# A change to a kernel

A Trainium2 kernel in raw Bass. Each change is traced through the code before it is run; then its result is given, and at the end why.

## The inputs

From the reference program:

~~~python
D_MODEL = 1024
BATCH = 1
SEQ = 1024
DEPTH = 2
DEC_BATCH = 8
DEC_SEQ = 16
PAST_LEN = 1024
CHUNK = 64
A_HEADS = 8
A_KV_HEADS = 2
A_GROUP = A_HEADS // A_KV_HEADS
HEAD_DIM = 64
A_Q = A_HEADS * HEAD_DIM
A_KV = A_KV_HEADS * HEAD_DIM
WINDOW = 128
WIN_CHUNKS = WINDOW // CHUNK
ROPE_DIM = HEAD_DIM // 4
ROPE_THETA = 500000.0
CONV_CH = D_MODEL // 2
CONV_W = 31
M_HEADS = 4
M_WIDTH = D_MODEL
M_DIM = M_WIDTH // M_HEADS
QK_CONV_W = 4
D_FF = 4 * D_MODEL
EVEN_IN = A_Q + 2 * A_KV + 2 * CONV_CH
EVEN_MIX = A_Q + CONV_CH
ODD_IN = 4 * M_WIDTH + 2 * M_HEADS
N_EVEN = (DEPTH + 1) // 2
N_ODD = DEPTH // 2
EPS = 1e-6
kernel_name = 'hybrid_streaming_swa_conformer_mlstm_step'
~~~

The reference program's inputs, by name, type and shape:

~~~text
x_prompt: float32 [1, 1024, 1024]
x_sample: float32 [8, 16, 1024]
cache_swa_k: float32 [1, 8, 128, 2, 64]
cache_swa_v: float32 [1, 8, 128, 2, 64]
state_conv: float32 [1, 8, 30, 512]
state_qk_conv: float32 [1, 8, 3, 2048]
state_mlstm_C: float32 [1, 8, 4, 256, 256]
state_mlstm_n: float32 [1, 8, 4, 256]
state_mlstm_m: float32 [1, 8, 4]
norm_mix_g: float32 [2, 1024]
norm_ffn_g: float32 [2, 1024]
norm_out_g: float32 [1024]
w_in_even: float32 [1, 1024, 1792]
attn_sink: float32 [1, 8]
conv_w: float32 [1, 31, 512]
conv_b: float32 [1, 512]
conv_ln_g: float32 [1, 512]
conv_ln_b: float32 [1, 512]
w_out_even: float32 [1, 1024, 1024]
w_in_odd: float32 [1, 1024, 4104]
qk_conv_w: float32 [1, 4, 2048]
qk_conv_b: float32 [1, 2048]
gate_b_i: float32 [1, 4]
gate_b_f: float32 [1, 4]
mlstm_norm_g: float32 [1, 1024]
w_out_odd: float32 [1, 1024, 1024]
w_ff1: float32 [2, 1024, 4096]
w_ff2: float32 [2, 4096, 1024]
~~~

## The kernel

This version passes the check below. Parts that the changes do not touch are left out, as marked.

~~~python
import concourse.bass as bass
from concourse import mybir
from contextlib import ExitStack
F32 = mybir.dt.float32
F32R = mybir.dt.float32r
ALU = mybir.AluOpType
ACT = mybir.ActivationFunctionType
AX = mybir.AxisListType.X
P = 128
D = 1024
KT = D // P
TP = 1024
NB, TB = 8, 16
T = TP + NB * TB
NT = 3
TN = T // NT
EPS = 1e-6
NEG = -1e30
CH = 64
NCH = TP // CH
HD = 64
WIN = 128
# ... lines 23 to 25 left out
HIST = CW - 1
CT = 4
EXT = HIST + TP + NB * (HIST + TB)
MH = 4
MD = 256
MA = MD + 1
LC = 128
NLC = TP // LC
QW = 4
QH = QW - 1
QEXT = QH + TP + NB * (QH + TB)
FC = 8
FK = 4
U_IN0, U_OUT0, U_FF0 = 0, 14, 22
U_GATE = U_FF0 + FC * 8
U_HEAD = U_GATE + 1
# ... lines 42 to 45 left out
B_GATE = B_FF0 + FC * 12
B_HEAD = B_GATE + 1
B_OUT1 = B_HEAD + MH * 8
# ... lines 49 to 54 left out
C_LG = C_CB + CT
# ... lines 56 to 63 left out
NCOL = C_MH + MH * 16
K_ID, K_ONE, K_PERM, K_CAUS, K_BLK = range(5)
# ... lines 66 to 76 stand in the diff
        def sb(name, shape, dt=F32):
            return es.enter_context(nc.sbuf_tensor(name, shape, dt))
        def sem(name):
            return es.enter_context(nc.semaphore(name))
        cols = sb("cols", [P, NCOL])
        mats = sb("mats", [P, NK, P])
        head_par = sb("head_par", [P, NH])
        w_raw = sb("w_raw", [P, 2, D])
# ... lines 85 to 101 stand in the diff
                n = 1
                for s in shape:
                    n *= s
                v = buf[:, at[0]:at[0] + n]
                at[0] += n
                if len(shape) == 2:
                    v = v.rearrange("p (a b) -> p a b", a=shape[0])
                if len(shape) == 3:
                    v = v.rearrange("p (a b c) -> p a b c", a=shape[0], b=shape[1])
                return v
            return take
        take = carve(mid)
# ... lines 114 to 116 left out
        take = carve(low)
        ext = take(CT + 1, EXT)
        vT = take(T)
        take = carve(high)
# ... lines 121 to 124 left out
        take = carve(mid)
# ... lines 126 to 128 left out
        take = carve(mid)
# ... lines 130 to 135 left out
        nsink = take(5)
        st = take(2, 16)
# ... lines 138 to 162 stand in the diff
        wcb = take(MH, 16)
        wch = take(16)
        mend = take(16)
        ws8 = take(NB)
# ... lines 167 to 173 stand in the diff
        x_in = [sem(f"x_in{k}") for k in range(KT)]
        w_in = [sem(f"w_in{s}") for s in range(2)]
        w_taken, w_high, w_split = sem("w_taken"), sem("w_high"), sem("w_split")
        block_done, evicted = sem("block_done"), sem("evicted")
        sq_done, ssq_copy, ssq_done = sem("sq_done"), sem("ssq_copy"), sem("ssq_done")
        aux_done, aux_read, rsum_done, rbc_done = [sem(n) for n in ("aux_done", "aux_read", "rsum_done", "rbc_done")]
        hi_done, lo_done, hsq_done, h_done = [sem(n) for n in ("hi_done", "lo_done", "hsq_done", "h_done")]
        pads, sig_done, ext_done, conv_done, rope_done, v_in_place, kc_done, kv_out = [sem(n) for n in (
            "pads", "sig_done", "ext_done", "conv_done", "rope_done", "v_in_place", "kc_done", "kv_out")]
        conv_out = [sem(f"conv_state_out{j}") for j in range(CT)]
        ln_centred, ln_sq, ln_v, ln_rstd, ln_scaled, ln_y, ln_hi, ln_lo = [sem("ln_" + n) for n in (
            "centred", "sq", "var", "rstd", "scaled", "y", "hi", "lo")]
        q_staged, s_done, stat_done, m_done, p_done, t_done, pt_done, pe_step, pv_done, den_done, o_done, ot_done, \
            ahi_done, mixed = [sem("att_" + n) for n in (
                "staged", "scores", "stat", "max", "probs", "tr", "tr_copied", "step", "pv", "den", "out", "out_tr",
                "hi", "mixed")]
        spilled, gates_act, gate_rows, g_out = sem("spilled"), sem("gates_act"), sem("gate_rows"), sem("gate_out")
        par_in, head_set, qconv, qsilu, osig, vtr, vcp = [sem("m_" + n) for n in (
# ... lines 192 to 206 stand in the diff
        AX_R0, AX_KROPE, AX_V, AX_QROPE = 0, 3, 6, 12
        AX_LN = AX_QROPE + 4 * NT
# ... lines 209 to 214 left out
        def out3(b):
            s = 3 * (b % 2)
            return psum[:, s:s + 3, 0:TN]
        def by3(v):
            return v.rearrange("p (a b) -> p a b", a=NT)
        def gain(m, k):
            return cols[:, C_G + KT * m + k:C_G + KT * m + k + 1]
        def tok(i):
            return slice(i * TN, (i + 1) * TN)
# ... lines 224 to 238 left out
        def _(pool):
# ... lines 240 to 249 left out
            def single(u, used):
                split(u % 2, u // 2 + 1, u + 1, used)
# ... lines 252 to 263 left out
            single(U_GATE, B_GATE - 2)
# ... lines 265 to 289 stand in the diff
                    split(u % 2, i + (u // 2 + 1), 2 * i + (u + 1), 2 * i + (B_OUT1 + s + 1))
            ff(U_FF1, B_FF1)
        @block.tensor
        def _(pe):
            mm = nc.tensor.matmul
            tr = nc.tensor.transpose
# ... lines 296 to 304 left out
            def unit(s, units, b, free, ready=None):
                pe.wait_ge(w_split, units)
                if free is not None:
                    pe.wait_ge(evicted, free)
                for k in range(KT):
                    if ready is not None:
                        ready(k)
                    r = passes(s, k, k, b, a_hi, a_lo, k == 0, k == KT - 1)
                r.then_inc(block_done, 1)
# ... lines 314 to 380 left out
            def scores(c, p):
                if p == 0:
                    pe.wait_ge(q_staged, c + 1)
                if not (isinstance(c, int) and c == 0):
                    pe.wait_ge(p_done, 2 * c + p - 1)
                nb = blocks_of(c)
                for v in range(2):
                    r = mm(psum[:, p, 192 * v:192 * v + CH * nb], qs[:, v, 2 * p:2 * p + 2, :],
                           kT[:, bass.ds(CH * c - CH * (nb - 1), CH * nb)], start=True, stop=True)
                r.then_inc(s_done, 1)
# ... lines 391 to 476 left out
            with pe.Fori(0, 4) as i:
                for s in range(2):
                    unit(s, 2 * i + (U_OUT0 + s + 1), s, 2 * i + (B_OUT0 + s - 1))
            token_sums(AX_R1, 1)
# ... lines 481 to 486 stand in the diff
                                for i in range(min(4, NLC + 1 - 4 * g))])
# ... lines 488 to 574 stand in the diff
                u, b = U_OUT1 + j, B_OUT1 + j
                unit(u % 2, u + 1, b, b - 1, split_ready(3 * KT) if j == 0 else None)
# ... lines 577 to 580 left out
        def _(dve):
            V = nc.vector
            for counted in [h_done, mix_done, csu_done, mix_out, cp_out] + cs_out + qh_out:
                dve.sem_inc(counted, ONE)
            def rest(m, k, n, src=None, g=None):
                dve.wait_ge(hi_done, n)
                src = x[:, k, :] if src is None else src
                V.scalar_tensor_tensor(out=a_lo[:, k, :], in0=src, scalar=1.0 if m is None else gain(m, k),
                                       in1=a_hi[:, k, :].bitcast(F32), op0=ALU.mult, op1=ALU.subtract)\
                    .then_inc(lo_done, 1)
# ... lines 591 to 607 left out
            def project(b, dst):
                dve.wait_ge(block_done, b + 1)
                V.tensor_tensor(by3(dst), out3(b), by3(rbc[:, :]), ALU.mult).then_inc(evicted, 1)
# ... lines 611 to 651 left out
            def conv(j, first, last):
                src, dst = ext[:, j + 1, :], ext[:, j, :]
# ... lines 654 to 656 left out
                if first == 0:
# ... lines 658 to 667 left out
                    first = 1
# ... lines 669 to 701 left out
            for g in range(6):
                dve.wait_ge(aux_done, AX_V + g + 1)
                n, dst = (CH, v64[0:CH, 4 * g:4 * g + 4, :]) if g < 4 else (TB, v16[0:TB, 4 * g - 16:4 * g - 12, :])
# ... lines 705 to 779 left out
            def mixed_in(c, p):
                n = 2 * c + p
                dve.wait_ge(ot_done, n + 1)
                src = psum[:, 6 + p, P:2 * P].rearrange("p (j q) -> p j q", j=2)
# ... lines 784 to 825 left out
            def s_mixed(b, s, n):
                dve.wait_ge(ot_done, n + 1)
                at = slice(TP + TB * b, TP + TB * (b + 1))
                def src(h_):
                    return psum[h_, 6 + s, P + h_.start:P + h_.stop].rearrange("p (j q) -> p j q", j=4)
# ... lines 831 to 854 left out
            def row(ins):
# ... lines 856 to 861 stand in the diff
            row(V.memset(gp[R4, TP:T:TB], 0.0))
            V.memset(gd[R4, :], 0.0)
            V.memset(rows[:, :], 0.0)
            dve.wait_ge(block_done, B_GATE + 1)
            gsrc = out3(B_GATE)
            V.tensor_tensor(by3(gz)[0:64], gsrc[0:64], by3(rbc[:, :])[0:64], ALU.mult).then_inc(evicted, 1)
            dve.wait_ge(evicted, B_GATE + 1)
            row(V.tensor_scalar(gt[0:64, :], gz[0:64, :], cols[0:64, C_GB:C_GB + 1], None, ALU.add))
# ... lines 870 to 875 stand in the diff
            m0 = cols[R4, C_M0:C_M0 + NB]
            row(V.tensor_tensor(gz[R4, TP:T:TB], gg[R4, TP:T:TB], m0, ALU.max))
            row(V.tensor_copy(gd[R4, LC:TP:LC], gb[R4, LC - 1:TP - 1:LC]))
            row(V.memset(gd[R4, TP:T:TB], NEG))
# ... lines 880 to 885 stand in the diff
            row(V.tensor_copy(gp[R4, TP:T].rearrange("p (c t) -> p c t", t=TB),
                              m0.unsqueeze(2).to_broadcast([MH, NB, TB])))
            row(V.tensor_copy(gd[R4, 0:TP].rearrange("p (c t) -> p c t", t=LC),
# ... lines 889 to 914 left out
            row(V.tensor_scalar(rtc[:, :, Q_WS, :], rtc[:, :, Q_WS, :], MD ** -0.5, None, ALU.mult))
# ... lines 916 to 923 stand in the diff
                                1.0, None, ALU.mult).then_inc(head_set, 1)
                dve.wait_ge(head_set, 2 * h + 1)
                V.tensor_scalar(ws8[:, :], cols[:, C_BSEL:C_BSEL + NB], rth[:, NLC, Q_WS:Q_WS + 1], None, ALU.mult)\
# ... lines 927 to 935 stand in the diff
                    dve.wait_ge(block_done, 8 * h + (B_HEAD + j + 1))
                    dve.wait_ge(qh_in[i], 16 * h + 16)
                    dve.wait_ge(qh_out[(i + 2) % 4], 32 * h + (32 * (i >= 2) + ONE))
# ... lines 939 to 941 left out
                    V.tensor_tensor(sample(e[:, QH + TP:QEXT], QH, QH + TB), sample(z[:, 2, TP - 2 * TN:TN], 0, TB),
                                    sample(rbc[:, TP:T], 0, TB), ALU.mult).then_inc(evicted, 1)
                    dve.wait_ge(evicted, 8 * h + (B_HEAD + j + 1))
                    if i == 0:
                        dve.wait_ge(par_in, 16 * h + 16)
                    dst = mk[:, i, :] if i < 2 else mq[:, i - 2, :]
                    es_ = e[:, QH + TP:QEXT].rearrange("p (b w) -> p b w", w=QH + TB)
                    for r in range(QW):
                        w = head_par[:, H_W + QW * i + r:H_W + QW * i + r + 1]
                        for part, (o, a) in enumerate((
# ... lines 952 to 956 left out
                            else:
# ... lines 958 to 1029 stand in the diff
            for k in range(KT):
                rest(3, k, 4 * KT + k + 1)
# ... lines 1032 to 1038 left out
        def _(act):
            A = nc.scalar.activation
            dma = act.dma_start
            def high_part(m, k, src=None):
                src = x[:, k, :] if src is None else src
                A(a_hi[:, k, :], src, ACT.Copy, scale=1.0 if m is None else gain(m, k)).then_inc(hi_done, 1)
# ... lines 1045 to 1113 left out
            for i in range(NT):
                act.wait_ge(ln_scaled, i + 1)
                for j in range(CT):
                    A(ext[:, j, tok(i)], ext[:, j, tok(i)], ACT.Silu, bias=cols[:, C_LB + j:C_LB + j + 1],
                      scale=cols[:, C_LG + j:C_LG + j + 1]).then_inc(ln_y, 1)
# ... lines 1119 to 1172 left out
            A(gz[32:36, :], gt[32:36, :], ACT.Abs).then_inc(gact_own, 1)
            act.wait_ge(gact_own, 1)
            A(gz[32:36, :], gz[32:36, :], ACT.Exp, scale=-1.0).then_inc(gact_own, 1)
            act.wait_ge(gact_own, 2)
            A(gz[32:36, :], gz[32:36, :], ACT.Ln, bias=1.0).then_inc(gates_act, 1)
# ... lines 1178 to 1181 left out
                    r.then_inc(gates_act, 1)
# ... lines 1183 to 1189 stand in the diff
                    e = qext[:, i % 2, QH + TP:QEXT].rearrange("p (b w) -> p b w", w=QH + TB)
# ... lines 1191 to 1200 stand in the diff
                history(0)
# ... lines 1202 to 1207 stand in the diff
                    act.wait_ge(qh_in[i], 16 * h + 16)
                    e = qext[:, i % 2, :]
                    dma(t["qk_p"][h, i], e[:, TP:TP + QH]).then_inc(qh_out[i], 16)
# ... lines 1211 to 1213 left out
                    dst = mk[:, i, :] if i < 2 else mq[:, i - 2, :]
                    A(dst, dst, ACT.Silu).then_inc(qsilu, 1)
# ... lines 1216 to 1294 stand in the diff
            for k in range(KT):
                high_part(3, k)
# ... lines 1297 to 1299 left out
            for k in range(KT):
                act.wait_ge(y_done, k + 1)
                dma(t["y"][k], x[:, k, :]).then_inc(y_out, 16)
# ... lines 1303 to 1403 left out
def _put_back(r):
# ... lines 1405 to 1422 left out
    ks = r["k_s"].reshape(2, HD, NB, WIN).transpose(2, 3, 0, 1)[None]
# ... lines 1424 to 1443 left out
~~~

## The check

Each version is built for the chip and then run in the instruction-level simulator with its race detector on. The run must end, and the outputs must be finite and agree with the reference within bounds. A version can fail by a data race, a semaphore race, a deadlock, NaN or inf, wrong values, a read of memory that it has not written, or a refusal by the build. The simulator fills memory that was never written with NaN and refuses most reads of bytes that still belong to an earlier tile.

## Change 1, to the kernel above

~~~diff
--- before.py
+++ after.py
@@ -66,11 +66,20 @@
 NK = 5
 H_W, H_B, H_G, H_SEL = 0, 16, 20, 22
 NH = H_SEL + P
-NCS = 3
-CS_USES = [len(range(s, NB, NCS)) for s in range(NCS)]
+NCS = 4
+CS_USES = NB // NCS
+SEQ = list(range(NLC - 1)) + [NLC, NLC - 1]
+STREAMS = [[b] for b in range(NLC - 2)] + [[NLC - 2, NLC - 1], [], []]
+PIECES = [[0, 1], [2], [3], [4], [5], [6], [7], [8, 9], [10, 11]]
+PIECE_BANK, STREAM_BANK = 6, 7
+LAST_O = 4
+RELOADED = [[], [0, 1], [2, 3], [4, 5]]
+HT = 288
 ONE = 1
 NSINK = 2
 GATE_TO_EXP, GATE_ROWS = 20, 21
+LOW = 6 * EXT + T
+HIGH = (NLC + 1) * MA + 2 * QEXT + 2 * NB * P + 2 * MA + NCS * 2 * MA
 def build(nc, t):
     es = ExitStack()
     with es:
@@ -85,17 +94,19 @@
         w_hi = sb("w_hi", [P, 2, D], F32R)
         w_lo = sb("w_lo", [P, 2, D], F32R)
         a_hi = sb("a_hi", [P, KT, T], F32R)
-        a_lo = sb("a_lo", [P, KT, T], F32R)
-        low = sb("low", [P, KT * T])
+        with nc.sbuf_tensor("a_lo", [P, KT, T], F32R) as a_lo:
+            pass
+        back = sb("back", [P, KT, T])
+        low = sb("low", [P, LOW])
         rbc = sb("rbc", [P, T])
         mid = sb("mid", [P, 6784])
         with nc.sbuf_tensor("h_hi", [P, FK, T], F32R) as h_hi, nc.sbuf_tensor("h_lo", [P, FK, T], F32R) as h_lo:
             pass
-        high = sb("high", [P, 2 * FK * T])
+        high = sb("high", [P, HIGH])
         psum = es.enter_context(nc.psum_tensor("psum", [P, 8, 512], F32))
         ident = mats[:, K_ID, :]
         ones = mats[:, K_ONE, :]
-        x = low[:, :].rearrange("p (k t) -> p k t", k=KT)
+        x = low[:, 0:KT * T].rearrange("p (k t) -> p k t", k=KT)
         def carve(buf):
             at = [0]
             def take(*shape):
@@ -138,25 +149,27 @@
         lnsq = carve(mid)(CT, TN)
         take = carve(low)
         mq, mk, mo, mv = take(2, T), take(2, T), take(2, T), take(2, T)
+        ks = take(MD)
         take = carve(high)
         vaug = take(NLC + 1, MA)
         qext = take(2, QEXT)
         qx = take(2, NB, P)
         cst = take(2, MA)
         csl = take(NCS, 2 * MA)
+        high_end = sb("kwm", [P, 2, MD])
         take = carve(high)
         gz, gt, glf, gb, gg, gd, gm, gp = [take(T) for _ in range(8)]
         take = carve(mid)
         mix = take(2, T)
         mneg = take(T)
         rows = mix[:, 0, :]
-        ge = mix[:, 1, :]
         eM = take(2, P)
         sT = take(2, P)
         tB = take(2, MA + 1)
         num = take(2, MA + 1)
         kw = take(2, MD)
         hn = take(2, MD)
+        kwm = high_end
         rtc = take(NLC + 1, 4, MH)
         rth = take(NLC + 1, 4)
         wc16 = take(16)
@@ -167,7 +180,6 @@
         sm = take(2, 8)
         wd = take(MH * 16)
         junk = take(MD)
-        mixed_h = high[:, :].rearrange("p (k t) -> p k t", k=KT)
         Q_INT, Q_WS, Q_G, Q_EM = range(4)
         cols_in, mats_in, cs_tab_in, cache_in, hist_in = [sem(n) for n in (
             "cols_in", "mats_in", "cos_sin_in", "cache_in", "hist_in")]
@@ -192,15 +204,16 @@
             "par_in", "head_set", "conv", "silu", "ogate", "vtr", "vcopied")]
         qh_in = [sem(f"m_hist_in{i}") for i in range(4)]
         qh_out = [sem(f"m_hist_out{i}") for i in range(4)]
-        es_done, e_done, st_done, ktr, kw_done, ab_done, tb_done, num_done, c_done, cu_done, dn_done, ss_done, \
+        es_done, e_done, st_done, intra_done, kw_done, ab_done, tb_done, num_done, c_done, cu_done, dn_done, ss_done, \
             sc_own, sc_done, hn_done, ht_done, mix_done = [sem("m_" + n) for n in (
-                "scores", "decay", "gated", "ktr", "kw", "numer", "inter_scaled", "num", "delta", "state", "den",
+                "scores", "decay", "gated", "intra", "kw", "numer", "inter_scaled", "num", "delta", "state", "den",
                 "ss", "pow", "scale", "hn", "hT", "mix")]
         cs_in = [sem(f"m_cs_in{s}") for s in range(NCS)]
         cs_out = [sem(f"m_cs_out{s}") for s in range(NCS)]
         qx_done, kwm_done, csc_done, csu_done, cp_out, mix_out, mix_in = [sem("m_" + n) for n in (
             "qx", "kwm", "sample_delta", "sample_state", "prompt_out", "mix_out", "mix_in")]
         gact_own = sem("gates_act_own")
+        piece_done, piece_out = sem("piece_done"), sem("piece_out")
         mix_back = [sem(f"mix_back{h}") for h in range(MH)]
         y_done, y_out = sem("y_done"), sem("y_out")
         block = es.enter_context(nc.Block())
@@ -265,25 +278,32 @@
             single(U_HEAD, B_GATE)
             single(U_HEAD + 1, B_GATE + 1)
             pool.wait_ge(cols_in, 16)
-            with pool.Fori(0, MH) as h:
+            for j in (2, 3):
+                single(U_HEAD + j, B_HEAD + j - 1)
+            def head(h, last):
                 def head_unit(j):
                     u = U_HEAD + j
                     split(u % 2, 4 * h + (u // 2 + 1), 8 * h + (u + 1), 8 * h + (B_HEAD + j - 1))
-                for j in range(2, 8):
+                for j in range(4, 8):
                     head_unit(j)
-                for c in range(NLC + 1):
-                    s = c % 2
-                    pool.wait_ge(ss_done, 9 * h + (c + 1))
+                for p in range(NLC + 1):
+                    s = p % 2
+                    pool.wait_ge(ss_done, 9 * h + (p + 1))
                     nc.gpsimd.tensor_tensor(sm[:, s, 4:5], sm[:, s, 3:4], cols[:, C_POW:C_POW + 1], ALU.add)\
                         .then_inc(sc_own, 1)
-                    pool.wait_ge(sc_own, 18 * h + (2 * c + 1))
+                    pool.wait_ge(sc_own, 18 * h + (2 * p + 1))
                     nc.gpsimd.tensor_tensor(sm[:, s, 5:6], sm[:, s, 4:5], cols[:, C_POW + 1:C_POW + 2], ALU.pow)\
                         .then_inc(sc_own, 1)
-                    pool.wait_ge(sc_own, 18 * h + (2 * c + 2))
+                    pool.wait_ge(sc_own, 18 * h + (2 * p + 2))
                     nc.gpsimd.tensor_tensor(sm[:, s, 6:7], sm[:, s, 5:6], sm[:, s, 2:3], ALU.mult)\
                         .then_inc(sc_done, 1)
-                    if c in (4, 5):
-                        head_unit(c + 4)
+                    if p in (3, 4):
+                        head_unit(p + 5)
+                    if p in (7, 8) and not last:
+                        head_unit(p + 3)
+            with pool.Fori(0, MH - 1) as h:
+                head(h, False)
+            head(MH - 1, True)
             with pool.Fori(0, 3) as i:
                 for s in range(2):
                     u = U_OUT1 + 2 + s
@@ -481,6 +501,8 @@
             ff(U_FF0, B_FF0, KT)
             token_sums(AX_R2, 2)
             unit(0, U_GATE + 1, B_GATE, B_GATE - 1, split_ready(2 * KT))
+            for j in range(2):
+                unit((U_HEAD + j) % 2, U_HEAD + j + 1, B_HEAD + j, B_HEAD + j - 1)
             pe.wait_ge(gates_act, 4)
             for g in range(3):
                 aux(AX_GT + g, [(P, P * i, P * i + P, rows[:, P * (4 * g + i):P * (4 * g + i + 1)])
@@ -488,87 +510,131 @@
             pe.wait_ge(gate_rows, GATE_ROWS)
             aux(AX_WC, [(0, MH * 16, (ones[0:MH, :], wd[0:MH, :], True, True))])
             pe.wait_ge(aux_read, AX_R3)
-            with pe.Fori(0, MH) as h:
-                for j in range(8):
-                    u, b = U_HEAD + j, B_HEAD + j
-                    if j == 0:
-                        pe.wait_ge(mix_done, 9 * h + ONE)
-                        pe.wait_ge(csu_done, 8 * h + ONE)
-                    unit(u % 2, 8 * h + (u + 1), b, 8 * h + (b - 1))
-                for c in range(NLC + 1):
-                    if c >= 2:
-                        pe.wait_ge(vcp, 9 * h + (c - 1))
+            def head(h, last):
+                def turn(n, src):
+                    if n >= 2:
+                        pe.wait_ge(vcp, 10 * h + (n - 1))
                     for j in range(2):
-                        r = tr(psum[:, 6 + c % 2, P * j:P * j + P], mv[:, j, LC * c:LC * (c + 1)], ident)
+                        r = tr(psum[:, 6 + n % 2, P * j:P * j + P], src(j), ident)
                     r.then_inc(vtr, 1)
-                pe.wait_ge(evicted, 8 * h + (B_HEAD + 8))
-                pe.wait_ge(vcp, 9 * h + 9)
+                pe.wait_ge(mix_done, 9 * h + ONE)
+                pe.wait_ge(csu_done, 8 * h + ONE)
+                for j in range(2, 6):
+                    b = B_HEAD + j
+                    unit((U_HEAD + j) % 2, 8 * h + (U_HEAD + j + 1), b, 8 * h + (b - 1))
+                    if j == 2:
+                        pe.wait_ge(evicted, 8 * h + (B_HEAD + 2))
+                    for n in range(2 * j - 4, 2 * j - 2 + (j == 5)):
+                        turn(n, lambda i: mv[:, i, LC * n:LC * (n + 1)])
+                pe.wait_ge(qsilu, 4 * h + 2)
+                turn(NLC + 1, lambda i: mk[:, i, TP:T])
+                pe.wait_ge(evicted, 8 * h + (B_HEAD + 6))
+                pe.wait_ge(vcp, 10 * h + 10)
                 pe.wait_ge(qsilu, 4 * h + 4)
                 pe.wait_ge(par_in, 16 * h + 16)
-                def scores(c):
-                    s = c % 2
-                    if c >= 2:
-                        pe.wait_ge(st_done, 9 * h + (c - 1))
+                def piece(m):
+                    g, n = m // 6, m % 6
+                    if last and g:
+                        return
+                    i, e = n // 2, n % 2
+                    j = 6 + 2 * g + e
+                    s = (U_HEAD + j) % 2
+                    if i == 0:
+                        pe.wait_ge(w_split, 8 * h + (U_HEAD + j + 1))
+                    if g and n == 0:
+                        pe.wait_ge(evicted, 8 * h + (B_HEAD + 8))
+                    elif n == 5:
+                        pe.wait_ge(evicted, 8 * h + (B_HEAD + 7 + 2 * g))
+                    elif n > 0:
+                        pe.wait_ge(piece_out, 8 * h + (4 * g + n))
+                    for k in range(KT):
+                        for q, (w, a) in enumerate(((w_hi, a_hi), (w_hi, a_lo), (w_lo, a_hi))):
+                            r = mm(psum[:, PIECE_BANK, 0:TN], w[:, s, k * P:(k + 1) * P], a[:, k, tok(i)],
+                                   start=k == 0 and q == 0, stop=k == KT - 1 and q == 2)
+                    r.then_inc(piece_done if i < 2 else block_done, 1)
+                def scores(p):
+                    c, s = SEQ[p], p % 2
+                    if p >= 2:
+                        pe.wait_ge(st_done, 9 * h + (p - 1))
+                        pe.wait_ge(kw_done, 8 * h + (p - 1 if p < NLC else NLC - 1))
                     q = slice(LC * c, LC * (c + 1))
                     mm(psum[:, s, 0:P], head_par[0:MH, H_SEL:H_SEL + P], mneg[0:MH, q], start=True, stop=False)
                     mm(psum[:, s, 0:P], ident, mats[:, K_CAUS if c < NLC else K_BLK, :], start=False, stop=True)
                     for k in range(2):
                         r = mm(psum[:, s, P:2 * P], mk[:, k, q], mq[:, k, q], start=k == 0, stop=k == 1)
+                    if c < NLC:
+                        for k in range(2):
+                            r = tr(psum[:, s, 2 * P + P * k:3 * P + P * k], mk[:, k, q], ident)
                     r.then_inc(es_done, 1)
-                    if c >= 1:
-                        pe.wait_ge(kw_done, 8 * h + c)
+                def intra(p):
+                    pe.wait_ge(st_done, 9 * h + (p + 1))
+                    if p >= 1:
+                        pe.wait_ge(num_done, 9 * h + p)
+                    if p >= 2:
+                        pe.wait_ge(mix_done, 9 * h + (p - 1 + ONE))
+                    mm(psum[:, 2, 0:MA], sT[:, p % 2, :], vaug[:, SEQ[p], :], start=True, stop=True)\
+                        .then_inc(intra_done, 1)
+                def stream(b, c, first):
+                    s = b % NCS
+                    pe.wait_ge(cs_in[s], 16 * CS_USES * h + 16 * (b // NCS + 1))
                     for k in range(2):
-                        r = tr(psum[:, 6, P * k:P * k + P], mk[:, k, q], ident)
-                    r.then_inc(ktr, 1)
-                def intra(c):
-                    pe.wait_ge(st_done, 9 * h + (c + 1))
-                    if c >= 1:
-                        pe.wait_ge(num_done, 9 * h + c)
-                    return mm(psum[:, 2, 0:MA], sT[:, c % 2, :], vaug[:, c, :], start=True, stop=True)
-                def hidden_back(c):
-                    pe.wait_ge(hn_done, 9 * h + (c + 1))
-                    if c >= 1:
-                        pe.wait_ge(mix_done, 9 * h + (c + ONE))
-                    for k in range(2):
-                        r = tr(psum[:, 7, P * k:P * k + P], hn[:, c % 2, P * k:P * k + P], ident)
-                    r.then_inc(ht_done, 1)
-                scores(0)
-                for c in range(NLC):
-                    q = slice(LC * c, LC * (c + 1))
-                    scores(c + 1)
-                    intra(c)
-                    pe.wait_ge(cu_done, 9 * h + (c + 1))
-                    for k in range(2):
-                        r = mm(psum[:, 3, 0:MA], mq[:, k, q], cst[:, k, :], start=k == 0, stop=k == 1)
-                    r.then_inc(ab_done, 1)
-                    pe.wait_ge(kw_done, 8 * h + (c + 1))
-                    for k in range(2):
-                        r = mm(psum[:, 4 + k, 0:MA], kw[:, c % 2, P * k:P * k + P], vaug[:, c, :],
-                               start=True, stop=True)
-                    r.then_inc(c_done, 1)
-                    if c >= 1:
-                        hidden_back(c - 1)
-                intra(NLC)
-                pe.wait_ge(qx_done, h + 1)
-                pe.wait_ge(cu_done, 9 * h + 9)
-                for b in range(NB):
-                    s = b % NCS
-                    pe.wait_ge(cs_in[s], 16 * CS_USES[s] * h + 16 * (b // NCS + 1))
-                    for k in range(2):
-                        r = mm(psum[:, 3, 0:MA], qx[:, k, b, :], csl[:, s, MA * k:MA * (k + 1)],
+                        r = mm(psum[:, STREAM_BANK, 0:MA], qx[:, k, b, :], csl[:, s, MA * k:MA * (k + 1)],
                                start=b == 0 and k == 0, stop=b == NB - 1 and k == 1)
                     if b == NB - 1:
                         r.then_inc(ab_done, 1)
                     pe.wait_ge(kwm_done, 8 * h + (b + 1))
-                    if b >= 1:
+                    if first:
+                        pe.wait_ge(cu_done, 9 * h + (c + 2))
+                    else:
                         pe.wait_ge(csu_done, 8 * h + (b + ONE))
                     for k in range(2):
-                        r = mm(psum[:, 4 + k, 0:MA], kw[:, b % 2, P * k:P * k + P], vaug[:, NLC, :],
+                        r = mm(psum[:, 4 + k, 0:MA], kwm[:, b % 2, P * k:P * k + P], vaug[:, NLC, :],
                                start=True, stop=True)
                     r.then_inc(csc_done, 1)
-                    if b == 0:
-                        hidden_back(NLC - 1)
+                def hidden_back(p):
+                    pe.wait_ge(hn_done, 9 * h + (p + 1))
+                    if p >= 1:
+                        pe.wait_ge(mix_done, 9 * h + (p + ONE))
+                    pe.wait_ge(num_done, 9 * h + min(p + 2, NLC + 1))
+                    pe.wait_ge(tb_done, 9 * h + min(p + 2, NLC + 1))
+                    for k in range(2):
+                        r = tr(psum[:, 2 + k, HT:HT + P], hn[:, p % 2, P * k:P * k + P], ident)
+                    r.then_inc(ht_done, 1)
+                scores(0)
+                pe.wait_ge(qx_done, h + 1)
+                for p in range(NLC + 1):
+                    c = SEQ[p]
+                    q = slice(LC * c, LC * (c + 1))
+                    if p < NLC:
+                        scores(p + 1)
+                    piece(PIECES[p][0])
+                    intra(p)
+                    if c < NLC:
+                        pe.wait_ge(cu_done, 9 * h + (c + 1))
+                        if p >= 1:
+                            pe.wait_ge(tb_done, 9 * h + p)
+                        for k in range(2):
+                            r = mm(psum[:, 3, 0:MA], mq[:, k, q], cst[:, k, :], start=k == 0, stop=k == 1)
+                        r.then_inc(ab_done, 1)
+                        pe.wait_ge(kw_done, 8 * h + (c + 1))
+                        if c >= 1:
+                            pe.wait_ge(csu_done, 8 * h + (min(c + (c == NLC - 1), NB) + ONE))
+                        for k in range(2):
+                            r = mm(psum[:, 4 + k, 0:MA], kw[:, c % 2, P * k:P * k + P], vaug[:, c, :],
+                                   start=True, stop=True)
+                        r.then_inc(c_done, 1)
+                    if p < NLC:
+                        for m in PIECES[p][1:]:
+                            piece(m)
+                    for b in STREAMS[p]:
+                        stream(b, c, b == STREAMS[p][0])
+                    if p >= 1:
+                        hidden_back(p - 1)
+                piece(PIECES[NLC][1])
                 hidden_back(NLC)
+            with pe.Fori(0, MH - 1) as h:
+                head(h, False)
+            head(MH - 1, True)
             pe.wait_ge(mix_done, 9 * MH + ONE)
             pe.wait_ge(csu_done, 8 * MH + ONE)
             for j in range(8):
@@ -856,6 +922,9 @@
                 rowc[0] += 1
                 ins.then_inc(gate_rows, 1)
                 dve.wait_ge(gate_rows, rowc[0])
+            def first_values(j):
+                dve.wait_ge(spilled, 16 * KT)
+                project(B_HEAD + j, mv[:, j, :])
             R4 = slice(0, MH)
             row(V.memset(gp[R4, :], 1.0))
             row(V.memset(gp[R4, 0:TP:LC], 0.0))
@@ -870,6 +939,7 @@
             row(V.tensor_scalar(gm[32:36, :], gt[32:36, :], 0.0, None, ALU.min))
             dve.wait_ge(gates_act, 1)
             row(V.tensor_tensor(glf[R4, :], gm[32:36, :], gz[32:36, :], ALU.subtract))
+            first_values(0)
             row(V.tensor_tensor_scan(gb[R4, :], gp[R4, :], glf[R4, :], 0.0, ALU.mult, ALU.add))
             row(V.tensor_tensor(gg[R4, :], gt[R4, :], gb[R4, :], ALU.subtract))
             row(V.tensor_copy(gz[R4, :], gg[R4, :]))
@@ -880,6 +950,7 @@
             row(V.tensor_tensor_scan(gm[R4, :], gd[R4, :], gz[R4, :], 0.0, ALU.add, ALU.max))
             V.tensor_tensor(mend[R4, 0:8], gb[R4, LC - 1:TP:LC], gm[R4, LC - 1:TP:LC], ALU.add)
             row(V.tensor_tensor(mend[R4, 8:16], gb[R4, TP + TB - 1:T:TB], gm[R4, TP + TB - 1:T:TB], ALU.add))
+            first_values(1)
             row(V.memset(gp[R4, 0:LC], 0.0))
             row(V.tensor_copy(gp[R4, LC:TP].rearrange("p (c t) -> p c t", t=LC),
                               mend[R4, 0:7].unsqueeze(2).to_broadcast([MH, NLC - 1, LC])))
@@ -916,8 +987,8 @@
             V.memset(qext[:, :, 0:QH], 0.0)
             V.memset(vaug[:, :, MD:MA], 1.0)
             row(V.memset(qx[:, :, :, :], 0.0))
-            dve.wait_ge(spilled, 16 * KT)
-            with dve.Fori(0, MH) as h:
+            def head(h, last):
+                dve.wait_ge(mix_done, 9 * h + ONE)
                 V.tensor_scalar(rth[:, :, :], rtc[:, :, :, bass.ds(h, 1)].rearrange("p c q o -> p c (q o)"),
                                 1.0, None, ALU.mult)
                 V.tensor_scalar(wch[:, :], wcb[:, bass.ds(h, 1), :].rearrange("p o i -> p (o i)"),
@@ -927,9 +998,6 @@
                     .then_inc(head_set, 1)
                 dve.wait_ge(cp_out, 16 * h + ONE)
                 V.memset(cst[:, :, :], 0.0).then_inc(cu_done, 1)
-                def leave(j, dst):
-                    dve.wait_ge(block_done, 8 * h + (B_HEAD + j + 1))
-                    V.tensor_tensor(by3(dst), out3(B_HEAD + j), by3(rbc[:, :]), ALU.mult).then_inc(evicted, 1)
                 def qk_ext(j):
                     i, s = j - 2, j % 2
                     e, z = qext[:, s, :], out3(B_HEAD + j)
@@ -958,72 +1026,97 @@
                                 dve.wait_ge(qconv, 32 * h + (8 * i + 2 * r + part - 1))
                                 V.scalar_tensor_tensor(out=o, in0=a, scalar=w, in1=o, op0=ALU.mult, op1=ALU.add)\
                                     .then_inc(qconv, 1)
-                leave(0, mv[:, 0, :])
-                leave(1, mv[:, 1, :])
                 for j in range(2, 6):
                     qk_ext(j)
-                leave(6, mo[:, 0, :])
-                leave(7, mo[:, 1, :])
                 dve.wait_ge(qsilu, 4 * h + 4)
                 for b in range(NB):
                     r = V.tensor_copy(qx[:, :, b, TB * b:TB * (b + 1)], mq[:, :, TP + TB * b:TP + TB * (b + 1)])
                 r.then_inc(qx_done, 1)
-                dve.wait_ge(osig, 2 * h + 2)
                 dve.wait_ge(mix_out, 16 * h + ONE)
-                def gated(c):
-                    s = c % 2
-                    dve.wait_ge(e_done, 9 * h + (c + 1))
+                def piece(m):
+                    g, n = m // 6, m % 6
+                    if last and g:
+                        return
+                    i, e = n // 2, n % 2
+                    if i < 2:
+                        dve.wait_ge(piece_done, 8 * h + (4 * g + n + 1))
+                    else:
+                        dve.wait_ge(block_done, 8 * h + (B_HEAD + 7 + 2 * g + e))
+                    if g and n == 0:
+                        dve.wait_ge(vcp, 10 * h + 9)
+                    V.tensor_tensor((mo, mv)[g][:, e, tok(i)], psum[:, PIECE_BANK, 0:TN], rbc[:, tok(i)], ALU.mult)\
+                        .then_inc(piece_out if i < 2 else evicted, 1)
+                def gated(p):
+                    s = p % 2
+                    dve.wait_ge(e_done, 9 * h + (p + 1))
+                    if SEQ[p] < NLC:
+                        dve.wait_ge(kw_done, 8 * h + (SEQ[p] + 1))
                     V.scalar_tensor_tensor(out=sT[:, s, :], in0=psum[:, s, P:2 * P], scalar=MD ** -0.5,
                                            in1=eM[:, s, :], op0=ALU.mult, op1=ALU.mult).then_inc(st_done, 1)
-                def numerator(c):
-                    s = c % 2
-                    dve.wait_ge(tb_done, 9 * h + (c + 1))
+                def numerator(p):
+                    s = p % 2
+                    dve.wait_ge(intra_done, 9 * h + (p + 1))
+                    dve.wait_ge(tb_done, 9 * h + (p + 1))
                     V.tensor_tensor(num[:, s, 0:MA], psum[:, 2, 0:MA], tB[:, s, 0:MA], ALU.add).then_inc(num_done, 1)
-                    dve.wait_ge(num_done, 9 * h + (c + 1))
+                    dve.wait_ge(num_done, 9 * h + (p + 1))
                     den = num[:, s, MD:MA]
                     V.scalar_tensor_tensor(out=sm[:, s, 0:1], in0=den, scalar=-1.0, in1=den, op0=ALU.mult,
                                            op1=ALU.max).then_inc(dn_done, 1)
-                    dve.wait_ge(dn_done, 27 * h + (3 * c + 1))
-                    V.tensor_scalar(sm[:, s, 1:2], sm[:, s, 0:1], rth[:, c, Q_EM:Q_EM + 1], None, ALU.max)\
+                    dve.wait_ge(dn_done, 27 * h + (3 * p + 1))
+                    V.tensor_scalar(sm[:, s, 1:2], sm[:, s, 0:1], rth[:, SEQ[p], Q_EM:Q_EM + 1], None, ALU.max)\
                         .then_inc(dn_done, 1)
-                    dve.wait_ge(dn_done, 27 * h + (3 * c + 2))
+                    dve.wait_ge(dn_done, 27 * h + (3 * p + 2))
                     V.reciprocal(sm[:, s, 2:3], sm[:, s, 1:2]).then_inc(dn_done, 1)
-                def normed(c):
-                    s = c % 2
-                    dve.wait_ge(sc_done, 9 * h + (c + 1))
+                def normed(p):
+                    s = p % 2
+                    dve.wait_ge(sc_done, 9 * h + (p + 1))
                     V.tensor_scalar(hn[:, s, :], num[:, s, 0:MD], sm[:, s, 6:7], 16.0, ALU.mult, ALU.mult)\
                         .then_inc(hn_done, 1)
-                def gate_out(c):
+                def gate_out(p):
+                    c = SEQ[p]
                     q = slice(LC * c, LC * (c + 1))
-                    dve.wait_ge(ht_done, 9 * h + (c + 1))
+                    dve.wait_ge(ht_done, 9 * h + (p + 1))
+                    dve.wait_ge(osig, 6 * h + (2 * (LC * c // TN) + 2))
                     for k in range(2):
-                        r = V.scalar_tensor_tensor(out=mix[:, k, q], in0=psum[:, 7, P * k:P * k + P],
+                        r = V.scalar_tensor_tensor(out=mix[:, k, q], in0=psum[:, 2 + k, HT:HT + P],
                                                    scalar=head_par[:, H_G + k:H_G + k + 1], in1=mo[:, k, q],
                                                    op0=ALU.mult, op1=ALU.mult)
                     r.then_inc(mix_done, 1)
-                gated(0)
-                for c in range(NLC):
-                    numerator(c)
-                    dve.wait_ge(c_done, 8 * h + (c + 1))
-                    V.scalar_tensor_tensor(out=cst[:, :, :], in0=cst[:, :, :], scalar=wch[:, c:c + 1],
-                                           in1=psum[:, 4:6, 0:MA], op0=ALU.mult, op1=ALU.add).then_inc(cu_done, 1)
-                    gated(c + 1)
-                    if c >= 1:
-                        gate_out(c - 1)
-                    normed(c)
-                for b in range(NB):
+                def updated(b):
                     s = b % NCS
                     dve.wait_ge(csc_done, 8 * h + (b + 1))
                     m = csl[:, s, :].rearrange("p (k e) -> p k e", k=2)
                     V.scalar_tensor_tensor(out=m, in0=m, scalar=wch[:, 8 + b:9 + b], in1=psum[:, 4:6, 0:MA],
                                            op0=ALU.mult, op1=ALU.add).then_inc(csu_done, 1)
-                    if b == 0:
-                        gate_out(NLC - 1)
-                numerator(NLC)
-                normed(NLC)
+                gated(0)
+                for p in range(NLC + 1):
+                    c = SEQ[p]
+                    if p < NLC:
+                        gated(p + 1)
+                    piece(PIECES[p][0])
+                    if c < NLC:
+                        dve.wait_ge(c_done, 8 * h + (c + 1))
+                        V.scalar_tensor_tensor(out=cst[:, :, :], in0=cst[:, :, :], scalar=wch[:, c:c + 1],
+                                               in1=psum[:, 4:6, 0:MA], op0=ALU.mult, op1=ALU.add).then_inc(cu_done, 1)
+                    numerator(p)
+                    if p < NLC:
+                        for m in PIECES[p][1:]:
+                            piece(m)
+                    for b in STREAMS[p]:
+                        updated(b)
+                    if last and p > LAST_O:
+                        for k in RELOADED[p - LAST_O - 1]:
+                            rest(None, k, 3 * KT + k + 1, src=back[:, k, :])
+                    if p >= 1:
+                        gate_out(p - 1)
+                    normed(p)
+                piece(PIECES[NLC][1])
                 gate_out(NLC)
-            for k in range(KT):
-                rest(None, k, 3 * KT + k + 1, src=mixed_h[:, k, :])
+            with dve.Fori(0, MH - 1) as h:
+                head(h, False)
+            head(MH - 1, True)
+            for k in range(2):
+                rest(None, KT - 2 + k, 4 * KT - 1 + k, src=mix[:, k, :])
             for k in range(KT):
                 residual(B_OUT1 + k, B_OUT1 + k + 1, k, 48)
                 add_squares(3, k)
@@ -1183,7 +1276,7 @@
             A(wc16[0:MH, :], wc16[0:MH, :], ACT.Exp).then_inc(gates_act, 1)
             dma(t["m_out"], mend[0:MH, :]).then_inc(g_out, 16)
             act.wait_ge(gate_rows, GATE_ROWS + 2)
-            with act.Fori(0, MH) as h:
+            def head(h, last):
                 act.wait_ge(mix_done, 9 * h + ONE)
                 dma(head_par[:, :], t["head_par"][h]).then_inc(par_in, 16)
                 def history(i):
@@ -1191,10 +1284,7 @@
                     dma(e[:, :, 0:QH], t["qk_hist"][h, i]).then_inc(qh_in[i], 16)
                 def sample_in(b):
                     s = b % NCS
-                    if b < NCS:
-                        act.wait_ge(cs_out[s], 16 * CS_USES[s] * h + ONE)
-                    else:
-                        act.wait_ge(cs_out[s], 16 * CS_USES[s] * h + (16 * (b // NCS) + ONE))
+                    act.wait_ge(cs_out[s], 16 * CS_USES * h + (16 * (b // NCS) + ONE))
                     dma(csl[:, s, :], t["mem_in"][h, b]).then_inc(cs_in[s], 16)
                 for i in (2, 3):
                     act.wait_ge(qh_out[i], 32 * h + ONE)
@@ -1202,6 +1292,9 @@
                 history(1)
                 for b in range(NCS):
                     sample_in(b)
+                def turned(n, dst):
+                    act.wait_ge(vtr, 10 * h + (n + 1))
+                    A(dst, psum[:, 6 + n % 2, 0:MD], ACT.Copy).then_inc(vcp, 1)
                 for i in range(4):
                     j = i + 2
                     act.wait_ge(evicted, 8 * h + (B_HEAD + j + 1))
@@ -1216,79 +1309,94 @@
                     if i < 2:
                         act.wait_ge(qh_out[i], 32 * h + (32 + ONE))
                         history(i + 2)
-                for k in range(2):
-                    act.wait_ge(evicted, 8 * h + (B_HEAD + 7 + k))
-                    A(mo[:, k, :], mo[:, k, :], ACT.Sigmoid).then_inc(osig, 1)
-                for c in range(NLC + 1):
-                    act.wait_ge(vtr, 9 * h + (c + 1))
-                    A(vaug[:, c, 0:MD], psum[:, 6 + c % 2, 0:MD], ACT.Copy).then_inc(vcp, 1)
+                    for n in range(2 * i, 2 * i + 2 + (i == 3)):
+                        turned(n, vaug[:, n, 0:MD])
+                turned(NLC + 1, ks)
                 act.wait_ge(head_set, 2 * h + 2)
-                def decay(c):
-                    s = c % 2
-                    act.wait_ge(es_done, 9 * h + (c + 1))
-                    A(eM[:, s, :], psum[:, s, 0:P], ACT.Exp, bias=rth[:, c, Q_G:Q_G + 1]).then_inc(e_done, 1)
+                def decay(p):
+                    s = p % 2
+                    act.wait_ge(es_done, 9 * h + (p + 1))
+                    A(eM[:, s, :], psum[:, s, 0:P], ACT.Exp, bias=rth[:, SEQ[p], Q_G:Q_G + 1]).then_inc(e_done, 1)
                 def keys(c):
                     s = c % 2
-                    act.wait_ge(ktr, 9 * h + (c + 1))
                     if c >= 2:
                         act.wait_ge(c_done, 8 * h + (c - 1))
-                    A(kw[:, s, :], psum[:, 6, 0:MD], ACT.Copy, scale=rth[:, c, Q_WS:Q_WS + 1]).then_inc(kw_done, 1)
-                def inter(c):
-                    s = c % 2
-                    act.wait_ge(ab_done, 9 * h + (c + 1))
-                    A(tB[:, s, 0:MA], psum[:, 3, 0:MA], ACT.Copy, scale=rth[:, c, Q_INT:Q_INT + 1])\
+                    z = (c if c < NLC - 1 else NLC) % 2
+                    A(kw[:, s, :], psum[:, z, 2 * P:2 * P + MD], ACT.Copy, scale=rth[:, c, Q_WS:Q_WS + 1])\
+                        .then_inc(kw_done, 1)
+                def inter(p):
+                    s, z = p % 2, 3 if SEQ[p] < NLC else STREAM_BANK
+                    act.wait_ge(ab_done, 9 * h + (p + 1))
+                    A(tB[:, s, 0:MA], psum[:, z, 0:MA], ACT.Copy, scale=rth[:, SEQ[p], Q_INT:Q_INT + 1])\
                         .then_inc(tb_done, 1)
-                def sumsq(c):
-                    s = c % 2
-                    act.wait_ge(dn_done, 27 * h + (3 * c + 3))
+                def sumsq(p):
+                    s = p % 2
+                    act.wait_ge(dn_done, 27 * h + (3 * p + 3))
                     A(junk, num[:, s, 0:MD], ACT.Square, scale=sm[:, s, 2:3], accum_out=sm[:, s, 3:4])\
                         .then_inc(ss_done, 1)
                 def masked_keys(b):
-                    if b < 2:
-                        act.wait_ge(ktr, 9 * h + 9)
-                        act.wait_ge(c_done, 8 * h + (7 + b))
-                    else:
+                    if b >= 2:
                         act.wait_ge(csc_done, 8 * h + (b - 1))
-                    A(kw[:, b % 2, :], psum[:, 6, 0:MD], ACT.Copy, scale=ws8[:, b:b + 1]).then_inc(kwm_done, 1)
+                    A(kwm[:, b % 2, :], ks, ACT.Copy, scale=ws8[:, b:b + 1]).then_inc(kwm_done, 1)
                 def sample_out(b):
                     s = b % NCS
                     act.wait_ge(csu_done, 8 * h + (b + 1 + ONE))
                     dma(t["mem_s"][h, b], csl[:, s, :]).then_inc(cs_out[s], 16)
+                def ogate(m):
+                    if m < 4:
+                        act.wait_ge(piece_out, 8 * h + (m + 1))
+                    else:
+                        act.wait_ge(evicted, 8 * h + (B_HEAD + 3 + m))
+                    o = mo[:, m % 2, tok(m // 2)]
+                    A(o, o, ACT.Sigmoid).then_inc(osig, 1)
                 decay(0)
                 keys(0)
-                for c in range(NLC):
-                    inter(c)
-                    decay(c + 1)
-                    sumsq(c)
-                    if c + 1 < NLC:
-                        keys(c + 1)
+                masked_keys(0)
+                for p in range(NLC + 1):
+                    c = SEQ[p]
+                    if p < NLC:
+                        decay(p + 1)
+                        if SEQ[p + 1] < NLC:
+                            keys(SEQ[p + 1])
+                    inter(p)
+                    sumsq(p)
+                    for m in PIECES[p]:
+                        if m < 6:
+                            ogate(m)
+                    for b in (STREAMS[p + 1] if p < NLC else []):
+                        masked_keys(b)
+                    for b in (STREAMS[p - 1] if p else []):
+                        sample_out(b)
+                    if p >= 2:
+                        for b in STREAMS[p - 2]:
+                            if b + NCS < NB:
+                                sample_in(b + NCS)
+                    if last and p == LAST_O:
+                        act.wait_ge(block_done, B_OUT1)
+                        act.wait_ge(mix_out, 16 * (MH - 1) + ONE)
+                        for g in range(MH - 1):
+                            dma(back[:, 2 * g:2 * g + 2, :], t["mix_spill"][g]).then_inc(mix_back[g], 16)
+                    if last and p > LAST_O:
+                        for k in RELOADED[p - LAST_O - 1]:
+                            act.wait_ge(mix_back[k // 2], 16)
+                            high_part(None, k, back[:, k, :])
                 act.wait_ge(cu_done, 9 * h + 9)
                 dma(t["mem_p"][h], cst[:, :, :]).then_inc(cp_out, 16)
-                masked_keys(0)
-                masked_keys(1)
-                for b in range(NB):
-                    sample_out(b)
-                    if b + 2 < NB:
-                        masked_keys(b + 2)
-                    if b + NCS < NB:
-                        sample_in(b + NCS)
-                inter(NLC)
-                sumsq(NLC)
                 act.wait_ge(mix_done, 9 * h + (9 + ONE))
-                dma(t["mix_spill"][h], mix[:, :, :]).then_inc(mix_out, 16)
-            act.wait_ge(mix_out, 16 * MH + ONE)
-            act.wait_ge(cp_out, 16 * MH + ONE)
-            for s in range(NCS):
-                act.wait_ge(cs_out[s], 16 * CS_USES[s] * MH + ONE)
+                if not last:
+                    dma(t["mix_spill"][h], mix[:, :, :]).then_inc(mix_out, 16)
+            with act.Fori(0, MH - 1) as h:
+                head(h, False)
+            head(MH - 1, True)
+            for k in range(2):
+                high_part(None, KT - 2 + k, mix[:, k, :])
             for i in range(4):
                 act.wait_ge(qh_out[i], 32 * MH + ONE)
-            for h in range(MH):
-                dma(mixed_h[:, 2 * h:2 * h + 2, :], t["mix_spill"][h]).then_inc(mix_back[h], 16)
             for k in range(KT):
                 dma(x[:, k, :], t["x_spill"][k]).then_inc(x_in[k], 16)
-            for k in range(KT):
-                act.wait_ge(mix_back[k // 2], 16)
-                high_part(None, k, mixed_h[:, k, :])
+            for s in range(NCS):
+                act.wait_ge(cs_out[s], 16 * CS_USES * MH + ONE)
+            act.wait_ge(cp_out, 16 * MH + ONE)
             for k in range(KT):
                 act.wait_ge(evicted, B_OUT1 + k + 1)
                 square(3, k)
~~~

### Trace

1. Hunks, in order.
- Constants: `NCS` 4, `SEQ` = 0..6, 8, 7, `STREAMS`, `PIECES`, banks 6 and 7, `HT` 288, `LOW`, `HIGH`.
- `a_lo` freed and `back` (F32) allocated after it; `low` and `high` resized; `ks`, `kwm` new; `ge`, `mixed_h` removed.
- Semaphores: `ktr` becomes `intra_done`; `piece_done`, `piece_out` and a fourth `cs_in`/`cs_out` are new.
- Pool: splits reordered, last head peeled.
- PE: two units before the gates; `turn`, `piece` (bank 6), key transposes in banks 0/1, `stream` (banks 7, 4, 5), `hidden_back` in banks 2/3.
- DVE: `first_values`, `piece`, `updated`, `rest` from `back`.
- ACT: `turned`, `ogate`, reload into `back`, tail waits moved.

2. Sizes. EXT = 30+1024+8·46 = 1422, so LOW = 9684 floats; `mq..mv` plus `ks` take 9472. HIGH = 2313+2358+2048+514+2056 = 9289, exactly the carve, and above the 9216 of the gate rows.
Floats per partition: 640+150+6144+9216+9216+9684+1152+6784+9289+512 = 52787, or 211148 B. The Trainium skill, "SBUF — State Buffer", gives about 208 KiB usable. That leaves about 1,700 B for `cols` and padding. The constants under `NCOL` are left out, so the total cannot be closed; it fits while `NCOL` stays under about 400.
Any remaining use of `ge` would lie in lines left out.

3. `block_done` and `evicted`, as offsets from 8h+B_HEAD. Both stand at 2 on entry and at 6 after j=2..5. Pieces 4, 5, 10, 11 give 7, 8, 9, 10, and 10 is the next head's 2. DVE waits `7 + 2g + e`, which matches.
Bank 6 reuse: piece 0 follows `vcp` 10; n=1..4 wait `piece_out` 4g+n; n=5 waits `evicted` 7+2g; piece 6 waits `evicted` 8; the next `turn(0)` waits `evicted` 2. Each write follows the previous read.
The last head ends at B_HEAD+32 = `B_OUT1`.

4. Pool. Does a split block a scale step that its own unit needs? Unit 8 waits `block_done` 7 (piece 4, PE p=3) and unit 9 waits 8 (piece 5, p=4). Unit 10, issued after scale 7, waits piece 10, which needs only `piece_out` 8 from DVE p=7. Unit 11 waits piece 11, behind `hidden_back(7)`, which needs `sc_done` 8, already given. In the last head units 8 and 9 are `U_OUT1`+0/1, and the next loop starts at +2. No cycle.

5. `turn`/`turned`. PE issues n = 0,1 | 2,3 | 4,5 | 6,7,8 | 9, and ACT copies the same groups: ten per head. `turn(8)` waits `vcp` 7, given after Silu i=3, which depends on unit 5, already issued. Turn 9 reads `mk` after `qsilu` 2.
Is `ks` read stale on ACT? `masked_keys(0)` follows `decay(0)`, which waits `es_done`, and PE waited `vcp` 10h+10 before `scores(0)`. That chain orders it. Piece 6 overwrites `mv` only after `vcp` 10h+9.

6. Banks 0/1. Columns 0:128, 128:256 and 256:512 fill one bank, with groups issued one after another. The Trainium skill, "PSUM — Partial Sum Buffer", counts two readers of one bank as a collision. `gated(p)` waits `e_done` and `kw_done` SEQ[p]+1, so DVE reads after both ACT reads.
`scores(7)` waits `kw_done` 6 (c=5, slot 1) and `scores(8)` waits 7 (c=6, slot 0). `keys(7)` reads z=0, the slot of p=8. `gated(p)` rewrites `sT` after `numerator(p-2)` has waited `intra_done`.

7. Banks 2/3. `hidden_back(p-1)` writes 288:416 after `num_done` and `tb_done` reach p+1. `gate_out(p-1)` reads there and lifts `mix_done` to p+ONE, the value `intra(p+1)` waits for. The bank 3 matmuls follow `intra`; the Trainium skill, "TensorE: Matmul & The Clock Gate", states matmuls start and end in program order.
`ab_done` counts 1..7 for p=0..6, 8 from stream 7 and 9 for p=8, and `inter(7)` reads bank 7. That increment follows `intra(6)`, which waited `num_done` 6, so `tB[1]` is free. Nothing else writes bank 7 while its group is open.

8. Banks 4/5. Delta c waits `csu_done` c+ONE; stream b waits `cu_done` c+2; b=7 waits `updated(6)`; delta 7 waits all eight.
`masked_keys(7)` (ACT p=5) waits `csc_done` 6 from stream 5, which needs `kwm_done` 6, given at ACT p=4. `sample_in(7)` is issued at ACT p=5 and used at PE p=6. It waits `cs_out[3]` 32h+17, from `sample_out(3)` at p=4. These counts agree.

9. `osig`. TN = 384 is three chunks, so c=0, 3, 8 wait 2, 4, 6. `ogate` 0 and 1 run at ACT p=0 after DVE's pieces 0 and 1 respectively, and `gate_out(0)` comes at DVE p=1. `ogate(4)` waits `evicted` 7. The new `mix_done` wait at the DVE head start covers the rewrite of `mo`, `rth` and `wch`.

10. `back`. The DMAs wait `block_done` ≥ `B_OUT1` (piece 5, the last PE read of `a_lo` and `a_hi`) and `mix_out` 49 (three spills plus ONE). F32 to F32 needs no cast on the ACT queue.
k=0..5 are written under `back` before `high_part` reads them (`mix_back` 16). `rest` waits `hi_done` 25..30, reads `back[k]` and rewrites the same elements as `a_lo[k]`. k=6, 7 come from `mix` with `hi_done` 31, 32. All of `a_lo` is rewritten under its own name before `split_ready(3 * KT)`. At each of p=6..8, ACT up to its `high_part` needs nothing that DVE issues after the `rest` of that same p.

11. `first_values` writes `mv`, which lies over `x`, after `spilled` 128. Where the spill is issued is left out, so that earlier wait cannot be traced. PE unit B_HEAD+1 waits `evicted` B_GATE+1, given before any gate row it could block.
Tail: the `x` reload follows `mix_done` 9h+10, after the last reads of `mo`, `mq` and `mk`; `ks` lies beyond 9216. The `cs_out` and `cp_out` waits still precede the squares.

12. The printed lines show no unordered access, no miscount and no cycle. Open risks are the SBUF total (under 2 KiB spare before `cols`), then the in-place `back`/`a_lo` alias. The riskiest new access is the DMA into `back`, closed by `act.wait_ge(block_done, B_OUT1)`. The forecast is a pass, with a refusal by the build as the next most likely outcome.

Verdict before the run: it passes the check (chance of passing: 62 in 100).

### Result

The version passed the check.

## Why change 1 passed

A near version failed with a data race:

~~~text
PsumBankConflict: PSUM bank conflict (core 0): DVE READ(psum) and the earlier PE WRITE(psum) both use PSUM bank 2, partitions 0-31, and nothing orders them: the earlier instruction is PE instruction #7674 and engine DVE is only synchronized with PE instructions through #7673.
Prior Instruction I-3818 :  PE Matmult wait:S[m_mix]>=R[PE_tmp_3699] out=[dt.float32@psum_set+1024:[[4096, 128], [1, 257]]] in=[dt.float32@high_set+2056:[[9289, 128], [1, 257]], dt.float32@mid_set+3840:[[6784, 128], [1, 128]]] start_tensor_calc=True stop_tensor_calc=True tile_size=(128, 128) tile_position=(0, 0) 
[cut]
~~~

From that version to this one:

~~~diff
--- before.py
+++ after.py
@@ -205,7 +205,7 @@
         qh_in = [sem(f"m_hist_in{i}") for i in range(4)]
         qh_out = [sem(f"m_hist_out{i}") for i in range(4)]
-        es_done, e_done, st_done, ktr, kw_done, ab_done, tb_done, num_done, c_done, cu_done, dn_done, ss_done, \
+        es_done, e_done, st_done, intra_done, kw_done, ab_done, tb_done, num_done, c_done, cu_done, dn_done, ss_done, \
             sc_own, sc_done, hn_done, ht_done, mix_done = [sem("m_" + n) for n in (
-                "scores", "decay", "gated", "ktr", "kw", "numer", "inter_scaled", "num", "delta", "state", "den",
+                "scores", "decay", "gated", "intra", "kw", "numer", "inter_scaled", "num", "delta", "state", "den",
                 "ss", "pow", "scale", "hn", "hT", "mix")]
         cs_in = [sem(f"m_cs_in{s}") for s in range(NCS)]
@@ -573,5 +573,6 @@
                     if p >= 2:
                         pe.wait_ge(mix_done, 9 * h + (p - 1 + ONE))
-                    mm(psum[:, 2, 0:MA], sT[:, p % 2, :], vaug[:, SEQ[p], :], start=True, stop=True)
+                    mm(psum[:, 2, 0:MA], sT[:, p % 2, :], vaug[:, SEQ[p], :], start=True, stop=True)\
+                        .then_inc(intra_done, 1)
                 def stream(b, c, first):
                     s = b % NCS
@@ -1055,4 +1056,5 @@
                 def numerator(p):
                     s = p % 2
+                    dve.wait_ge(intra_done, 9 * h + (p + 1))
                     dve.wait_ge(tb_done, 9 * h + (p + 1))
                     V.tensor_tensor(num[:, s, 0:MA], psum[:, 2, 0:MA], tB[:, s, 0:MA], ALU.add).then_inc(num_done, 1)
~~~

The most exposed access is the bank 2 read in `numerator(p)`: `V.tensor_tensor(num[:, s, 0:MA], psum[:, 2, 0:MA], tB[:, s, 0:MA], ALU.add)`. The rule, from the message and the PSUM page named in step 6, is that a PE write and a DVE read of one bank and quadrant need a semaphore order; a collision gives an error status and wrong reads.

In the kernel before the change `tb_done` was enough. `intra(c)` always preceded the bank 3 matmuls that raise `ab_done`, and `inter` turns that into `tb_done`.

With `SEQ[7]` = 8 the chain breaks. The eighth `ab_done` comes from `stream` with b=7, issued at p=6, before `intra(7)`. So `tb_done` reaches 9h+8 without covering that write. The new `.then_inc(intra_done, 1)` and `dve.wait_ge(intra_done, 9 * h + (p + 1))` close it.

The near version lacks both lines. I-3818 waits on `m_mix`, writes 257 columns at `psum_set+1024` (bank 2) and reads `high_set+2056` = 8·257, which is `vaug[:, 8, :]`. Its other input, `mid_set+3840` = 2304+1152+256+128, is `sT[:, 1, :]`. That is `intra(7)`. The printed message does not name the reader, but the code leaves only `numerator(7)`: `intra(7)` waits for `gate_out(5)` through `mix_done`, and `gate_out(6)` waits for `ht_done` from `hidden_back(6)`, which PE issues after `intra(7)`. The pass settles nothing about the chip (not run).

The trace in hindsight. The forecast was right. No step names the deciding pair: step 7 saw that the eighth `ab_done` comes from stream 7, but tested only `tB[1]`, not the bank 2 read at p=7; `intra_done` appears in step 6 only for `sT`. Step 12 named the `back` DMA as riskiest instead. Step 2's sums recount (52787 floats, about 1,700 B spare). Steps 2 (`NCOL`, `ge`) and 11 (the spill) rested on left-out lines. The result settles the SBUF fit and any leftover `ge` in the build, and the earlier `spilled` wait and the `back`/`a_lo` alias in the simulator.

To carry over. When a change reorders loop trips so that one trip's PE increment is issued earlier, recheck for that trip every PSUM read that was ordered only through that increment. The matmul that writes the bank must still precede the increment, or the read needs another order after it, such as the matmul's own increment.
